# A change to a kernel

A Trainium2 kernel in raw Bass for eight cores. Each change is traced through the code before it is run; then its result is given, and at the end why.

## The inputs

From the reference program:

~~~python
D_MODEL = 2048
BATCH = 4
SEQ = 2048
DEPTH = 1
GRID_W = 64
CTX_LEN = 256
HEAD_DIM = 128
N_Q_HEADS = 12
N_KV_HEADS = 4
Q_PER_KV = N_Q_HEADS // N_KV_HEADS
N_FOURIER_GROUPS = 4
FOURIER_GROUP_DIM = 128
ATTN_WIDTH = N_Q_HEADS * HEAD_DIM
KV_WIDTH = N_KV_HEADS * HEAD_DIM
FOURIER_WIDTH = N_FOURIER_GROUPS * FOURIER_GROUP_DIM
IN_WIDTH = ATTN_WIDTH + 2 * KV_WIDTH + FOURIER_WIDTH
MIX_WIDTH = ATTN_WIDTH + FOURIER_WIDTH
D_FF = 4 * D_MODEL
Q_BLOCK = 128
ROPE_THETA = 10000.0
ROPE_AXIS_DIM = HEAD_DIM // 2
N_MOD = 6
EPS = 1e-6
kernel_name = "hybrid_gqa_fourier_dit_prefix_layer"
def setup_inputs(seed: int = 0) -> dict:
    key = jax.random.key(seed)
    ks = jax.random.split(key, 16)
    f32 = jnp.float32
    n = lambda k, shape, s: jax.random.normal(k, shape, f32) * s
    return {
        "x": n(ks[0], (BATCH, SEQ, D_MODEL), 1.0),
        "c": n(ks[1], (BATCH, D_MODEL), 1.0),
        "ctx": n(ks[2], (BATCH, CTX_LEN, D_MODEL), 1.0),
        "c_ctx": n(ks[3], (D_MODEL,), 1.0),
        "w_ada": n(ks[4], (DEPTH, D_MODEL, N_MOD * D_MODEL), D_MODEL ** -0.5),
        "b_ada": n(ks[5], (DEPTH, N_MOD * D_MODEL), 0.02),
        "norm1_g": 1.0 + n(ks[6], (DEPTH, D_MODEL), 0.02),
        "w_in": n(ks[7], (DEPTH, D_MODEL, IN_WIDTH), D_MODEL ** -0.5),
        "q_norm_g": 1.0 + n(ks[8], (DEPTH, HEAD_DIM), 0.02),
        "k_norm_g": 1.0 + n(ks[9], (DEPTH, HEAD_DIM), 0.02),
        "w_fourier": n(ks[10], (DEPTH, N_FOURIER_GROUPS, FOURIER_GROUP_DIM, FOURIER_GROUP_DIM), FOURIER_GROUP_DIM ** -0.5),
        "w_out": n(ks[11], (DEPTH, MIX_WIDTH, D_MODEL), MIX_WIDTH ** -0.5),
        "norm2_g": 1.0 + n(ks[12], (DEPTH, D_MODEL), 0.02),
        "w_mlp1": n(ks[13], (DEPTH, D_MODEL, D_FF), D_MODEL ** -0.5),
        "w_mlp2": n(ks[14], (DEPTH, D_FF, D_MODEL), D_FF ** -0.5),
        "final_norm_g": 1.0 + n(ks[15], (D_MODEL,), 0.02),
    }
~~~

## The kernel

This version passes the check below. Parts that the changes do not touch are left out, as marked.

~~~python
import numpy as np
from contextlib import ExitStack
import concourse.bass as bass
import concourse.mybir as mybir
from concourse.bass_utils import run_bass_kernel_spmd
F32 = mybir.dt.float32
BF16 = mybir.dt.bfloat16
ALU = mybir.AluOpType
AF = mybir.ActivationFunctionType
AX = mybir.AxisListType
D = 2048
SEQ = 2048
BATCH = 4
CTX = 256
NOWN = 1024
HD = 128
NQH = 12
NKV = 4
DFF = 8192
EPS = 1e-6
# ... lines 21 to 24 left out
GH = NQH // NKV
NT = 18
NB = 16
NPAIR = 9
NUNIT = 32
NSTEP = NUNIT * NPAIR
NQK = 42
QKU = [(t, 3) for t in range(NT)] + [(t, cb) for cb in range(3) for t in range(8)]
# ... lines 33 to 56 left out
def attention_plan():
# ... lines 58 to 60 left out
    for k in range(NSTEP):
        ui, pr = divmod(k, NPAIR)
# ... lines 63 to 94 left out
    t6, t7, out = 0, 0, []
    for items in plan:
        row = []
        for it in items:
# ... lines 99 to 105 left out
def build_program():
    nc = bass.Bass("TRN2", target_bir_lowering=False)
    def din(name, shape, dt=F32):
        return nc.dram_tensor(name, list(shape), dt, kind="ExternalInput").ap()
# ... lines 110 to 122 left out
    w1 = din("w1", [D, DFF])
# ... lines 124 to 134 left out
    out_d = nc.dram_tensor("out", [NOWN, D], F32, kind="ExternalOutput").ap()
    with ExitStack() as st:
# ... lines 137 to 147 left out
        def PSB(bank):
            return psum[:, bank * 512:(bank + 1) * 512].bitcast(BF16)
        o = 0
        ident = AV(o, 256, BF16); o += 256
# ... lines 152 to 185 left out
        ADAK = [AV(QT0 + i * 8 * KB, 8 * KB, BF16).rearrange("p (a n) -> p a n", a=2) for i in (2, 0, 1)]
# ... lines 187 to 205 left out
        ON = [AV(H0 + 54 * KB + i * 768, 768, BF16) for i in range(2)]
# ... lines 207 to 214 left out
        ACC = [AV(P0, 8 * KB), AV(P0 + 8 * KB, 8 * KB)] + [AV(QT0 + t * 8 * KB, 8 * KB) for t in range(6)]
# ... lines 216 to 221 left out
        JUNK2 = AV(T0, 4 * KB, BF16)
# ... lines 223 to 229 left out
        FGB = AV(base, 8 * KB)
        JH = AV(base + 8 * KB, 4 * KB, BF16)
        def st3(n):
            return (n % 32) * 3
        def st12(u):
            return 96 + (u % 13) * 12
        def col(c):
            return stat[:, c:c + 1]
        x3 = lambda ap: ap.rearrange("p (h d) -> p h d", h=4)
        x5 = lambda ap: ap.rearrange("p (h a f d) -> p h a f d", h=4, a=2, f=2)
        def sem(name):
            return st.enter_context(nc.semaphore(name))
        l_cc, l_cst, l_ident, l_qkg = sem('l_cc'), sem('l_cst'), sem('l_ident'), sem('l_qkg')
        l_xt = [sem('l_xt%d' % i) for i in range(4)]
        l_ada = [sem('l_ada%d' % i) for i in range(3)]
        l_adk = [sem('l_adk%d' % i) for i in range(3)]
        l_adb = [sem('l_adb%d' % i) for i in range(4)]
        l_wb = [sem('l_wb%d' % i) for i in range(2)]
        l_rope = [sem('l_rope%d' % i) for i in range(7)]
        l_ft, l_alt, l_four, l_selr, l_wof = sem('l_ft'), sem('l_alt'), sem('l_four'), sem('l_selr'), sem('l_wof')
        l_gt = [sem('l_gt%d' % i) for i in range(2)]
        l_acc = [sem('l_acc%d' % i) for i in range(8)]
        l_w2 = [sem('l_w2s%d' % i) for i in range(2)]
        l_fg, s_out = sem('l_fg'), sem('s_out')
        d_init, a_silu = sem('d_init'), sem('a_silu')
        a_xst, d_xn, p_xfl, d_xev = sem('a_xst'), sem('d_xn'), sem('p_xfl'), sem('d_xev')
        p_ada1, d_mrow, p_sel, d_modc, d_gs = sem('p_ada1'), sem('d_mrow'), sem('p_sel'), sem('d_modc'), sem('d_gs')
        p_v, a_vev = sem('p_v'), sem('a_vev')
        d_fold, p_u, a_uf, d_pq = sem('d_fold'), sem('p_u'), sem('a_uf'), sem('d_pq')
        d_shb, p_shk, d_krow = sem('d_shb'), sem('p_shk'), sem('d_krow')
        d_sh, a_sh = sem('d_sh'), sem('a_sh')
        p_qk, a_qst, d_qred, a_ra, d_qrb, d_qcos, d_qctx = (sem('p_qk'), sem('a_qst'), sem('d_qred'), sem('a_ra'), sem('d_qrb'), sem('d_qcos'), sem('d_qctx'))
        g_rope, g_xb, p_qfl, a_qev = sem('g_rope'), sem('g_xb'), sem('p_qfl'), sem('a_qev')
        p_adk, p_vp, d_vrow = sem('p_adk'), sem('p_vp'), sem('d_vrow')
# ... lines 264 to 272 stand in the diff
        NOPEN = 6
        WU_XN = (6, 9, 12, 14)
        FP = ((0, 2), (1, 3), (4, 6), (5, 7))
# ... lines 276 to 283 stand in the diff
            return (18 + n) % 4
        def bank_qk(u):
            return (2 + u) % 4 if u < 4 else u if u < NOPEN else u % 4
        def bank_s(k):
# ... lines 288 to 293 left out
            return {2: 3 + a, 3: 7, 5: 8 + a}[m]
        def norm_ahead(t):
            return ((3,), (), (4,), (5,), (6, 7), (8, 9))[t] if t < 6 else (t + 4,) if t + 4 < NT else ()
# ... lines 297 to 303 stand in the diff
            for jb in range(4):
                ins = e.matmul(PS(bank)[32 * jb:32 * jb + 32, :], lhsT=STP[:, kc, :], rhs=slots[p % len(slots)][:, kc % 2, jb * 512:(jb + 1) * 512],
                               start=kc == 0, stop=kc == 15, skip_group_check=True)
# ... lines 307 to 311 left out
        def pe_flip_x(e, t, b0):
            e.wait_ge(d_xn, t + 1)
            for half in range(2):
# ... lines 315 to 318 left out
                for k8 in range(8):
                    kc = half * 8 + k8
                    ins = e.transpose(out=PSB(b0 + half)[:, k8 * 128:(k8 + 1) * 128], in_=XN[t % 4][:, kc * 128:(kc + 1) * 128], identity=ident)
# ... lines 322 to 330 left out
        def pe_tokens(e):
# ... lines 332 to 343 left out
            for t in range(NT):
# ... lines 345 to 358 left out
        def pe_project_u(e, i, n):
# ... lines 360 to 364 left out
            elif n % 2 == 0:
# ... lines 366 to 389 left out
        def pe_adk(e, tick):
            if tick < 16:
                if tick % 2 == 0:
                    e.wait_ge(l_adk[(tick // 2) % 3], 16 * (tick // 6 + 1))
# ... lines 394 to 396 left out
                if tick % 2:
                    ins.then_inc(p_adk, 1)
# ... lines 399 to 447 left out
        def pe_qk(e):
            pe_k_first(e)
            tick = 2
            for u, (t, cb) in enumerate(QKU):
# ... lines 452 to 454 left out
                if cb < 3 and t == 0:
                    e.wait_ge(l_wb[slot], (80, 48, 96)[cb])
# ... lines 457 to 476 left out
        def pe_scores(e, k):
            ui, pr = divmod(k, NPAIR)
            qt, kh = divmod(ui, NKV)
            b0 = bank_s(k)
            if k == 0:
                e.wait_ge(a_ra, NQK - 2)
                e.wait_ge(a_qev, NT + 1)
# ... lines 484 to 488 left out
            if pr == 0 and qt >= 5:
                e.wait_ge(d_b6, qt - 4)
            for i in range(2):
                ch = pr * 2 + i
                ins = e.matmul(PS(b0 + i)[:, 0:GH * 128].rearrange("p (g n) -> p g n", g=GH), lhsT=kT[:, kh, ch * 128:(ch + 1) * 128],
                               rhs=qT[:, kh * GH:(kh + 1) * GH, qt * 128:(qt + 1) * 128], start=True, stop=True)
            ins.then_inc(p_s, 1)
        def pe_values(e, k):
            ui, pr = divmod(k, NPAIR)
            kh = ui % NKV
            e.wait_ge(a_pt, k + 1)
            if pr == 0 and ui >= 2:
                e.wait_ge(d_on, 2 * (ui - 1))
            if k == 8:
                e.wait_ge(d_b7, 2)
            for i in range(2):
                ch = pr * 2 + i
                for g in range(GH):
                    ins = e.matmul(PS(4 + ui % 2)[:, g * 129:(g + 1) * 129], lhsT=PT[k % 4][:, i, g * 128:(g + 1) * 128], rhs=V1[:, ch, kh, 0:129],
                                   start=ch == 0 and g == 0, stop=ch == 17, skip_group_check=True)
            ins.then_inc(p_pv, 1)
        def pe_ada2(e, what, m, a, t7):
# ... lines 511 to 519 left out
            elif what == 'sel':
                e.wait_ge(d_b7, t7)
                pe_select(e, 7, MODROW2).then_inc(p_b7, 1)
            elif what == 'bc':
# ... lines 524 to 526 left out
        def pe_fourier(e, what, x, g, c, t6):
            if what == 'w':
                if g == 0:
                    e.wait_ge(d_b6, t6)
                    e.wait_ge(l_four, 48)
                ins = e.matmul(PS(6)[:, g * 128:(g + 1) * 128], lhsT=(cc_t, sc_t)[x], rhs=wf_t[:, g, :], start=True, stop=True)
                if g == 3:
                    ins.then_inc(p_b6, 1)
            elif what in ('f', 's'):
                a = 0 if what == 'f' else 1
                if c == 0:
                    e.wait_ge(d_b6, t6)
                    e.wait_ge(l_ft, 16)
                ins = e.matmul(PS(6), lhsT=PQ[:, a, c, g * 128:(g + 1) * 128], rhs=FT[:, c, a, x * 512:(x + 1) * 512], start=c == 0, stop=c == 3 and a == 1)
                if c == 3 and a == 1:
                    ins.then_inc(p_b6, 1)
            elif what == 'x':
                e.wait_ge(l_alt, 16)
                e.matmul(PS(6), lhsT=EXT[:, g * 128:(g + 1) * 128], rhs=ALT[:, x * 512:(x + 1) * 512], start=False, stop=True).then_inc(p_b6, 1)
            else:
                if c == 0:
                    e.wait_ge(d_b6, t6)
                ab = ABT[(x * 4 + g) % 2]
# ... lines 550 to 555 stand in the diff
            pe_scores(e, 1)
            for k in range(NSTEP):
                if k + 2 < NSTEP:
                    pe_scores(e, k + 2)
                pe_values(e, k)
                for it, t6, t7 in PLAN[k]:
                    if it[0] == 'back':
                        if it[1] == NQK - 3:
                            e.wait_ge(a_qev, NQK - 3)
                        else:
                            e.wait_ge(d_b6, t6)
                        pe_qk_flip(e, it[1], 6).then_inc(p_b6, 1)
                    elif it[0] == 'vb':
                        e.wait_ge(d_vrow, 1)
                        e.wait_ge(l_selr, 16)
                        if t7:
                            e.wait_ge(d_b7, t7)
                        e.matmul(PS(7), lhsT=SELR[:, it[1], :], rhs=VROW, start=True, stop=True).then_inc(p_b7, 1)
                    elif it[0] == 'ada':
# ... lines 575 to 586 stand in the diff
                if g == 0 and kp < 4:
                    if kp == 0:
                        e.wait_ge(d_on, 2 * NUNIT)
                        e.wait_ge(d_b7, N7)
                else:
                    e.wait_ge(d_n2e, 8 * g + kp - 3)
                    e.wait_ge(a_n2e, 8 * g + kp - 3)
                for a in range(2):
                    for i in range(4):
                        kc = kp * 2 + a
                        if kp == 0 and a == 0:
                            e.wait_ge(d_n2x, 4 * g + i + 1)
# ... lines 599 to 605 stand in the diff
                    n = cb * 8 + t
                    if t == 0:
# ... lines 608 to 616 stand in the diff
                        pe_n2flip(e, 0, range(4, 8))
        def pe_mlp_up(e, b, j, tgs):
            if j == 0 and tgs[0] == 0:
                e.wait_ge(l_wb[b % 2], 16 * (6 + b // 2) + 48 * (b % 2))
            for tg in tgs:
                n = a_item(b, j, tg)
                if n < 3:
                    e.wait_ge(d_oacc, 2 * (n + (30 if n < 2 else 27)) + 1)
                if n >= 4:
                    e.wait_ge(a_a2, 2 * (n - 4) + 1)
            for kc in range(16):
                for tg in tgs:
                    if b == 0 and j == 0 and kc % 2 == 0:
                        e.wait_ge(d_n2e, 8 * tg + kc // 2 + 1)
                    if b == 0 and j == 0 and kc % 2 == 1:
                        e.wait_ge(a_n2e, 8 * tg + kc // 2 + 1)
                    ins = e.matmul(PS(a_item(b, j, tg) % 4), lhsT=WB[b % 2][:, kc, j * 128:(j + 1) * 128], rhs=h2T[:, kc, tg * 512:(tg + 1) * 512],
# ... lines 634 to 647 stand in the diff
                        e.wait_ge(a_n2e, 16)
                    if n == 0 and idx >= 2:
                        e.wait_ge(d_bacc, 2 * (idx - 2) + ci + 1)
                    ins = e.matmul(PS(b0 + ci), lhsT=A2T[b % 2][:, j, t * 128:(t + 1) * 128], rhs=W2C[b % 2][j][:, cb * 512:(cb + 1) * 512],
                                   start=n == 0, stop=n == len(js) - 1)
                    if n == len(js) - 1:
                        ins.then_inc(p_b, 1)
        def pe_mlp(e):
# ... lines 656 to 663 left out
            for b in range(NB - 2):
                for i in range(16):
                    if i % 4 == 0:
                        pe_mlp_up(e, b + 1, i // 4, (0, 1))
                    pe_mlp_down(e, 16 * b + i, (b,), i // 2, i % 2)
# ... lines 669 to 675 stand in the diff
            e.activation(out=col(c + 1), in_=col(c), func=AF.Ln, scale=1.0 / D, bias=EPS).then_inc(chain, 1)
            e.wait_ge(chain, 3 * k + 2)
            e.activation(out=col(c + 2), in_=col(c + 1), func=AF.Exp, scale=-0.5).then_inc(chain, 1)
        def act_norm_x(e, t):
            e.wait_ge(l_xt[t % 4], xt_done(t))
            act_root(e, XT[t % 4], st3(t), t, a_xst, JUNK1)
# ... lines 682 to 684 left out
        def act_tokens(e):
# ... lines 686 to 691 left out
            for t in range(NT):
# ... lines 693 to 696 left out
            act_v(e, NT - 1)
        def act_shift(e, kc):
            v = hT[:, 0:8, kc, :]
            e.activation(out=v, in_=v, func=AF.Identity, bias=modcol[:, 0, kc, 0:1], scale=1.0).then_inc(a_sh, 1)
# ... lines 701 to 712 left out
        def act_qk_scale(e, u):
# ... lines 714 to 719 left out
            for h in range(4):
                ins = e.activation(out=ra[:, h * 128:(h + 1) * 128], in_=PS(bank_qk(u))[:, h * 128:(h + 1) * 128], func=AF.Copy, scale=col(c + 8 + h))
            ins.then_inc(a_ra, 1)
        def act_qk(e):
            for u, (t, cb) in enumerate(QKU):
# ... lines 725 to 730 left out
                e.activation(out=SQ, in_=PS(bank_qk(u)), func=AF.Square).then_inc(a_qst, 1)
                if u >= 1:
                    act_qk_scale(e, u - 1)
                if u >= 3:
# ... lines 735 to 740 left out
                    if v == NT:
                        e.wait_ge(p_adk, 8)
                    dst = kT[:, :, tv * 128:(tv + 1) * 128] if cv == 3 else qT[:, cv * 4:(cv + 1) * 4, tv * 128:(tv + 1) * 128]
                    e.copy(out=dst, in_=PSB(bank_flip(v))[:, 0:512].rearrange("p (h n) -> p h n", h=4)).then_inc(a_qev, 1)
                e.wait_ge(d_qred, u + 1)
                e.activation(out=stat[:, c + 4:c + 8], in_=stat[:, c:c + 4], func=AF.Ln, scale=1.0 / HD, bias=EPS).then_inc(a_qst, 1)
                e.wait_ge(a_qst, 3 * u + 2)
                e.activation(out=stat[:, c + 8:c + 12], in_=stat[:, c + 4:c + 8], func=AF.Exp, scale=-0.5).then_inc(a_qst, 1)
# ... lines 749 to 752 left out
        def act_attention(e):
            for k in range(NSTEP):
# ... lines 755 to 758 left out
                src = psum[:, b0 * 512:(b0 + 2) * 512].rearrange("p (c n) -> p c n", c=2)[:, :, 0:GH * 128]
                e.activation(out=PT[k % 4], in_=src, func=AF.Exp, scale=SCALE).then_inc(a_pt, 1)
        def act_n2flip(e, g, kps):
            for kp in kps:
                kc = kp * 2 + 1
                e.wait_ge(p_n2, 8 * g + kp + 1)
                e.wait_ge(d_n2e, 8 * g + kp + 1)
                e.activation(out=h2T[:, kc, g * 512:(g + 1) * 512], in_=PSB(4 + kp % 4)[:, 512:1024], func=AF.Identity,
                             scale=gs[:, 2, kc:kc + 1], bias=modcol[:, 3, kc, 0:1]).then_inc(a_n2e, 1)
        def act_output(e):
# ... lines 769 to 776 stand in the diff
                    act_n2flip(e, 0, range(4, 8))
        def act_up(e, b, j, tg):
            n = a_item(b, j, tg)
            r = n % (2 if n < 4 else 4)
            e.wait_ge(p_a, n + 1)
            if n == 2 or n == 3:
                e.wait_ge(a_a2, 2 * (n - 2) + 2)
            if n >= 4:
                e.wait_ge(a_a2, 2 * (n - 4) + 2)
            e.activation(out=RSC[r], in_=PS(n % 4), func=AF.Relu).then_inc(a_a2, 1)
            if b >= 2 and j == 0 and tg == 0:
# ... lines 788 to 793 stand in the diff
            act_n2flip(e, 1, range(0, 4))
            act_up(e, 0, 2, 0)
            act_n2flip(e, 1, range(4, 8))
# ... lines 797 to 799 left out
            e.wait_ge(d_oacc, 64)
            for b in range(1, NB):
                for j in range(4):
                    for tg in range(2):
# ... lines 804 to 819 stand in the diff
            if t >= 4:
                e.wait_ge(p_xfl, 2 * (t - 4) + 2)
            e.tensor_scalar(out=XN[t % 4], in0=XT[t % 4], scalar1=col(c + 2), scalar2=None, op0=ALU.mult).then_inc(d_xn, 1)
        def dve_flip_x(e, t, b0):
            k = 1 if t >= 16 else 0
            for half in range(2):
                e.wait_ge(p_xfl, 2 * t + half + 1)
                e.tensor_tensor(out=hT[:, t, half * 8:(half + 1) * 8, :], in0=PSB(b0 + half).rearrange("p (k n) -> p k n", k=8),
                                in1=gs[:, k, half * 8:(half + 1) * 8].unsqueeze(2).to_broadcast([128, 8, 128]), op=ALU.mult).then_inc(d_xev, 1)
        def dve_columns(e, m, bank, done):
            e.tensor_tensor(out=modcol[:, m].rearrange("p (j q) r -> p q j r", q=4), in0=PS(bank)[:, 0:32].rearrange("p (q j r) -> p q j r", q=4, j=4),
                            in1=bcol[:, m].rearrange("p (j q) -> p q j", q=4).unsqueeze(3).to_broadcast([128, 4, 4, 2]), op=ALU.add).then_inc(done, 1)
        def dve_gs(e, k, m, r, gcol):
            e.scalar_tensor_tensor(out=gs[:, k, :], in0=modcol[:, m, :, r], scalar=1.0, in1=gcol, op0=ALU.add, op1=ALU.mult).then_inc(d_gs, 1)
        def dve_tokens(e):
# ... lines 835 to 841 left out
            e.scalar_tensor_tensor(out=sgn, in0=ident[:, 2:3], scalar=-1.0, in1=ident[:, 65:66], op0=ALU.mult, op1=ALU.subtract).then_inc(d_init, 1)
            e.wait_ge(d_init, 6)
            e.tensor_tensor(out=sgn, in0=sgn, in1=ident[:, 97:98], op=ALU.subtract).then_inc(d_init, 1)
# ... lines 845 to 858 left out
            for t in range(NT):
# ... lines 860 to 863 left out
        def dve_fold(e, i):
            t = (i // 4) * 8 + i % 4
            e.scalar_tensor_tensor(out=VT[i], in0=hT[:, t + 4], scalar=fcol[:, 16:17],
                                   in1=hT[:, t], op0=ALU.mult, op1=ALU.add).then_inc(d_fold, 1)
        def dve_shift(e, kc):
            v = hT[:, 0:8, kc, :]
            e.tensor_scalar(out=v, in0=v, scalar1=modcol[:, 0, kc, 0:1], scalar2=None, op0=ALU.add).then_inc(d_sh, 1)
        def dve_fourier_input(e):
            e.wait_ge(d_xn, NT)
            e.wait_ge(d_xev, 2 * NT)
            dve_fold(e, 0)
            dve_fold(e, 2)
            for c, (n_, m_) in enumerate(FP):
# ... lines 877 to 882 left out
                for v in range(2):
                    ucur = UF[2] if v == 1 and c % 2 == 0 else UF[c % 2]
                    e.scalar_tensor_tensor(out=PQ[:, v, c, :], in0=PS(bank), scalar=fcol[:, c * 4 + v:c * 4 + v + 1], in1=ucur,
                                           op0=ALU.mult, op1=ALU.add).then_inc(d_pq, 1)
                if c == 0:
                    e.tensor_copy(out=UFX, in_=PS(bank)[0:1, :]).then_inc(d_pq, 1)
        def dve_k_first(e):
# ... lines 890 to 905 left out
            e.scalar_tensor_tensor(out=KROW, in0=KHI, scalar=sgn, in1=PS(6), op0=ALU.mult, op1=ALU.add).then_inc(d_krow, 1)
            e.scalar_tensor_tensor(out=EXT, in0=KHI[0:3, :], scalar=sgn[0:3, :], in1=PS(6)[0:3, :], op0=ALU.mult, op1=ALU.add).then_inc(d_krow, 1)
            e.wait_ge(d_krow, 3)
            e.tensor_copy(out=EXT[0:1, :], in_=UFX).then_inc(d_krow, 1)
        def dve_qk_two(e, u):
            t, cb = QKU[u]
# ... lines 912 to 929 left out
        def dve_qk(e):
            dve_k_first(e)
            tick = 2
            for u, (t, cb) in enumerate(QKU):
                c = st12(u)
                e.wait_ge(a_qst, 3 * u + 1)
                e.tensor_reduce(out=stat[:, c:c + 4], in_=x3(SQ), axis=AX.X, op=ALU.add).then_inc(d_qred, 1)
# ... lines 937 to 941 left out
                for _ in range(K4_TICKS[t] if cb == 3 else 1 if cb == 0 and t >= 1 else 0):
                    if tick == 16:
                        e.wait_ge(p_adk, 8)
# ... lines 945 to 958 left out
        def dve_attention(e):
            for k in range(NSTEP):
                for it, t6, t7 in PLAN[k]:
                    if it[0] == 'back':
                        tv, cv = QKU[it[1]]
                        e.wait_ge(p_b6, t6 + 1)
                        e.tensor_copy(out=qT[:, cv * 4:(cv + 1) * 4, tv * 128:(tv + 1) * 128],
                                      in_=PSB(6)[:, 0:512].rearrange("p (h n) -> p h n", h=4)).then_inc(d_b6, 1)
                    elif it[0] == 'vb':
# ... lines 968 to 970 left out
                        else:
                            for t in (16, 17):
                                ins = e.tensor_tensor(out=V1[:, t, :, 0:128], in0=V1[:, t, :, 0:128], in1=PS(7).rearrange("p (h d) -> p h d", h=NKV), op=ALU.add)
                            ins.then_inc(d_b7, 1)
                    elif it[0] == 'ada':
                        what, m, a = it[1:]
# ... lines 977 to 979 left out
                        elif what == 'sel':
                            e.wait_ge(p_b7, b7_full(m, a))
                            dve_columns(e, m, 7, d_b7)
                        elif what == 'add':
# ... lines 984 to 986 left out
                            e.tensor_tensor(out=g, in0=PS(7), in1=g, op=ALU.add).then_inc(d_b7, 1)
                    elif it[0] == 'four':
                        what, x, g, c = it[1:]
                        if what == 'w' and g == 3:
                            e.wait_ge(p_b6, t6 + 1)
                            e.tensor_copy(out=wcs[:, x * 4:(x + 1) * 4, :], in_=PS(6).rearrange("p (g d) -> p g d", g=4)).then_inc(d_b6, 1)
                        if what == 'x' or (what == 's' and c == 3):
                            e.wait_ge(p_b6, t6 + 1)
                            e.tensor_copy(out=ABT[(x * 4 + g) % 2][:, 0 if what == 'x' else 1, :], in_=PS(6)).then_inc(d_b6, 1)
                        if what == 'o' and c == 1:
                            e.wait_ge(p_b6, t6 + 1)
                            e.tensor_copy(out=mixT[:, 12 + g, x * 512:(x + 1) * 512], in_=PS(6)).then_inc(d_b6, 1)
                    elif it[0] == 'flip':
                        qt, kh = divmod(it[1], NKV)
                        e.wait_ge(p_b6, t6 + 1)
                        e.tensor_copy(out=mixT[:, kh * GH:(kh + 1) * GH, qt * 128:(qt + 1) * 128],
                                      in_=PSB(6)[:, 0:GH * 128].rearrange("p (g n) -> p g n", g=GH)).then_inc(d_b6, 1)
                    elif it[0] == 'norm':
                        ui = it[1]
                        c, kh = st3(18 + ui), ui % NKV
                        o3 = PS(4 + ui % 2)[:, 0:GH * 129].rearrange("p (g d) -> p g d", g=GH)
                        e.wait_ge(p_pv, NPAIR * (ui + 1))
                        e.reciprocal(out=stat[:, c:c + 3].unsqueeze(2), in_=o3[:, :, 128:129]).then_inc(d_on, 1)
                        e.wait_ge(d_on, 2 * ui + 1)
                        if ui == 0:
                            e.wait_ge(d_b7, 1)
                        for g in range(GH):
                            ins = e.scalar_tensor_tensor(out=ON[ui % 2][:, g * 128:(g + 1) * 128], in0=o3[:, g, 0:128], scalar=col(c + g),
                                                         in1=RV[:, kh * 128:(kh + 1) * 128], op0=ALU.mult, op1=ALU.add)
                        ins.then_inc(d_on, 1)
        def dve_n2flip(e, g, kps):
            for kp in kps:
                kc = kp * 2
                e.wait_ge(p_n2, 8 * g + kp + 1)
                e.tensor_scalar(out=h2T[:, kc, g * 512:(g + 1) * 512], in0=PSB(4 + kp % 4)[:, 0:512], scalar1=gs[:, 2, kc:kc + 1],
                                scalar2=modcol[:, 3, kc, 0:1], op0=ALU.mult, op1=ALU.add).then_inc(d_n2e, 1)
        def dve_n2x(e, t):
            e.wait_ge(a_n2, 3 * t + 3)
            e.tensor_scalar(out=XN2[t % 4], in0=ACC[t], scalar1=col(st3(50 + t) + 2), scalar2=None, op0=ALU.mult).then_inc(d_n2x, 1)
        def dve_output(e):
            e.wait_ge(d_b7, N7)
            for cb in range(4):
                ca = slice(cb * 512, (cb + 1) * 512)
                for t in range(8):
                    n = cb * 8 + t
                    e.wait_ge(p_o, n + 1)
                    if n >= 4:
                        e.wait_ge(d_oacc, 2 * (n - 4) + 2)
                    e.tensor_tensor(out=TMPE[n % 4], in0=PS(n % 3), in1=GT1[:, ca], op=ALU.mult).then_inc(d_oacc, 1)
                    e.wait_ge(d_oacc, 2 * n + 1)
                    if cb == 0:
# ... lines 1038 to 1051 stand in the diff
                cb = cp * 2 + ci
                ca = slice(cb * 512, (cb + 1) * 512)
                e.wait_ge(p_b, 2 * idx + ci + 1)
                if idx < 16:
                    e.wait_ge(d_oacc, 64)
# ... lines 1057 to 1084 stand in the diff
            e.dma_start(out=slot, in_=w_ada[p * 256:p * 256 + 256, m * D:(m + 1) * D].rearrange("(a p) n -> p a n", p=128)).then_inc(done, 16)
        def pool_tokens(e):
            e.dma_start(out=ident, in_=ident_d[:, :]).then_inc(l_ident, 16)
            for p in range(8):
                if p >= 3:
                    e.wait_ge(p_ada1, p - 2)
                pool_ada(e, 1, p, ADA1[p % 3], l_ada[p % 3])
            pool_w(e, 0, w_in[:, 4 * 512:5 * 512])
# ... lines 1093 to 1095 left out
            for p in range(8):
# ... lines 1097 to 1099 left out
                if p == 6:
                    e.wait_ge(p_v, NT)
                    pool_w(e, 0, w_in[:, 3 * 512:4 * 512])
                pool_ada(e, 0, p, ADA1[p % 3], l_ada[p % 3])
        def pool_gains(e, u):
            if u < NQK and QKU[u][0] < 16:
# ... lines 1106 to 1109 left out
                e.tensor_tensor(out=ROPE[r % 7], in0=ROPE[r % 7], in1=qkg[:, gi:gi + 2, :], op=ALU.mult).then_inc(g_rope, 1)
        def pool_xb(e, u):
            if QKU[u][0] < 16:
                e.wait_ge(d_qcos, rope_no(u) + 1)
                if u >= 3:
                    e.wait_ge(p_qfl, u - 2)
                e.tensor_tensor(out=XB[u % 3], in0=RA[u % 2], in1=RB[u % 2], op=ALU.add).then_inc(g_xb, 1)
        def pool_qk(e):
# ... lines 1118 to 1124 stand in the diff
                    pool_gains(e, 1)
# ... lines 1126 to 1140 stand in the diff
                    e.dma_start(out=FT, in_=dft_d.rearrange("(c p) a n -> p c a n", p=128)).then_inc(l_ft, 16)
                    e.dma_start(out=ALT, in_=alt_d[:, :]).then_inc(l_alt, 16)
                if t == 7 and cb == 0:
                    e.wait_ge(p_qk, NT + 8)
                    pool_w(e, 1, w_in[:, 1024:1536])
                if t == 7 and cb == 1:
                    e.wait_ge(p_qk, NT + 16)
                    pool_w(e, 0, w_in[:, 4 * 512:5 * 512])
            pool_xb(e, NQK - 1)
        def pool_attention(e):
            for p in range(4):
# ... lines 1152 to 1155 left out
                pool_ada(e, ADAORD[0], p, ADA2[p], l_adb[p])
            for k in range(NSTEP):
                for it, t6, t7 in PLAN[k]:
                    if it[0] == 'ada' and it[1] == 'mm' and it[3] % 2:
                        i = ADAORD.index(it[2]) * 8 + it[3] // 2
                        if i + 4 < 24:
                            e.wait_ge(p_adb, i + 1)
                            pool_ada(e, ADAORD[(i + 4) // 8], (i + 4) % 8, ADA2[i % 4], l_adb[i % 4])
                    if it[0] == 'fetch':
                        e.wait_ge(p_b6, t6)
                        e.dma_start(out=WOF, in_=w_out[:, 0:512].rearrange("(k p) n -> p k n", p=128)).then_inc(l_wof, 16)
        def pool_w2(e, b):
# ... lines 1168 to 1178 stand in the diff
            e.wait_ge(p_adb, 24)
            pool_w(e, 1, w_out[:, 512:1024])
            pool_w(e, 0, w_out[:, 1024:1536])
# ... lines 1182 to 1187 stand in the diff
            pool_w(e, 0, w1[:, 0:512])
            e.wait_ge(p_o, 32)
            pool_w(e, 1, w1[:, 512:1024])
# ... lines 1191 to 1202 stand in the diff
                e.wait_ge(d_xn, t - 3)
            e.dma_start(out=XT[t % 4], in_=src).then_inc(l_xt[t % 4], 16)
        def sp_tokens(e):
            e.dma_start(out=ccol_t, in_=ccol[:, :]).then_inc(l_cc, 16)
# ... lines 1207 to 1220 left out
            for t in range(4, NT):
                sp_x(e, t)
        def sp_rope(e):
            e.wait_ge(p_ada1, 16)
            for u in range(NQK):
                t = QKU[u][0]
                if t < 16:
# ... lines 1228 to 1230 left out
                    if r == 22:
                        e.wait_ge(p_qk, NT)
# ... lines 1233 to 1237 left out
        def sp_attention(e):
            e.wait_ge(d_on, 2 * 3)
            e.dma_start(out=GT1, in_=bgate_d[:, 0, :]).then_inc(l_gt[0], 16)
            e.wait_ge(d_on, 2 * 11)
            e.dma_start(out=GT2, in_=bgate_d[:, 1, :]).then_inc(l_gt[1], 16)
            for k in range(NSTEP):
                for it, t6, t7 in PLAN[k]:
                    if it[0] == 'fetch':
                        e.wait_ge(p_b6, t6)
                        for t in range(2):
                            e.dma_start(out=ACC[t], in_=x_own[t * 128:(t + 1) * 128, :]).then_inc(l_acc[t], 16)
            e.wait_ge(p_pv, NSTEP)
            for t in range(2, 8):
                e.dma_start(out=ACC[t], in_=x_own[t * 128:(t + 1) * 128, :]).then_inc(l_acc[t], 16)
# ... lines 1252 to 1263 stand in the diff
                pe_tokens(e)
                pe_fourier_input(e)
                pe_qk(e)
                pe_attention(e)
# ... lines 1268 to 1270 left out
            def _(e):
# ... lines 1272 to 1278 left out
            def _(e):
# ... lines 1280 to 1286 left out
            def _(e):
# ... lines 1288 to 1292 left out
            def _(e):
# ... lines 1294 to 1308 left out
def _consts():
# ... lines 1310 to 1314 left out
    col = (t % 64).astype(np.float64)
    inv = 10000.0 ** (-np.arange(0, 64, 2, dtype=np.float64) / 64.0)
    ar = row[:, None] * inv[None, :]
    ac = col[:, None] * inv[None, :]
# ... lines 1319 to 1357 left out
def _in_maps(x, c, ctx, c_ctx, w_ada, b_ada, norm1_g, w_in, q_norm_g, k_norm_g, w_fourier,
             w_out, norm2_g, w_mlp1, w_mlp2, final_norm_g):
    K = _consts()
# ... lines 1361 to 1367 left out
    shared = dict(
# ... lines 1369 to 1374 left out
        ident=K['ident'], sel8=K['sel8'], selr=K['selr'], dft_cc=K['cc'], dft_sc=K['sc'],
# ... lines 1376 to 1401 left out
~~~

## The check

Each version is built for the chip and then run in the instruction-level simulator with its race detector on. The run must end, and the outputs must be finite and agree with the reference within bounds. A version can fail by a data race, a semaphore race, a deadlock, NaN or inf, wrong values, a read of memory that it has not written, or a refusal by the build. The simulator fills memory that was never written with NaN and refuses most reads of bytes that still belong to an earlier tile.

## Change 1, to the kernel above

~~~diff
--- before.py
+++ after.py
@@ -264,9 +264,9 @@
         p_s, a_pt, p_pv, d_on = sem('p_s'), sem('a_pt'), sem('p_pv'), sem('d_on')
         p_b6, d_b6, p_b7, d_b7, p_adb = sem('p_b6'), sem('d_b6'), sem('p_b7'), sem('d_b7'), sem('p_adb')
         p_o, d_oacc = sem('p_o'), sem('d_oacc')
-        a_n2, d_n2x, p_n2, d_n2e, a_n2e = sem('a_n2'), sem('d_n2x'), sem('p_n2'), sem('d_n2e'), sem('a_n2e')
+        a_n2a, a_n2, d_n2x, p_n2, d_n2e, a_n2e = sem('a_n2a'), sem('a_n2'), sem('d_n2x'), sem('p_n2'), sem('d_n2e'), sem('a_n2e')
         p_a, a_a2, p_b, d_bacc, g_w2 = sem('p_a'), sem('a_a2'), sem('p_b'), sem('d_bacc'), sem('g_w2')
-        a_fs, d_fst, d_fin = sem('a_fs'), sem('d_fst'), sem('d_fin')
+        a_fs, a_fin, g_fin, d_fin = sem('a_fs'), sem('a_fin'), sem('g_fin'), sem('d_fin')
         PLAN, N6, N7 = attention_plan()
         SHIFT_TICKS = (16, 17)
         U_TICKS = (1, 3, 5, 7)
@@ -276,8 +276,9 @@
         UF_DONE = (2, 3, 5, 6)
         ACT_KC = (1, 3, 5, 7, 9, 11, 13, 15)
         DVE_KC = (0, 2, 4, 6, 8, 10, 12, 14)
-        LATE_FLIPS = {13: (7, 8), 14: (9,), 15: (10, 11), 16: (12,), 17: (13, 14)}
-        K4_TICKS = [0] * 6 + [2 if t in (6, 12) else 1 for t in range(6, NT)]
+        LATE_FLIPS = {6: (0,), 7: (1,), 8: (2,), 9: (3, 4, 5), 10: (6,), 11: (7, 8)}
+        PIECE_AT = {1: 3, 2: 4, 4: 5, 7: 6, 10: 7}
+        K4_TICKS = [0] * 6 + [2 if t in (6, 16) else 1 for t in range(6, NT)]
         def ada1_need(m, p):
             return 16 * ((0 if m == 1 else (3, 3, 2)[p % 3]) + p // 3 + 1)
         def bank_u(n):
@@ -297,7 +298,7 @@
         def flip_ahead(t):
             return ((2,), (), (3,), (4,), (5,), (6, 7))[t] if t < 6 else (t + 2,) if t + 2 < NT else ()
         def flips_behind(u):
-            return (u - 6,) if u < 13 else LATE_FLIPS[u] if u < 18 else (u - 3,)
+            return LATE_FLIPS[u] if u < 12 else (u - 3,)
         def xt_done(t):
             return 16 * (t // 4 + 1)
         def pe_modulation(e, m, kc, bank, slots, p):
@@ -550,6 +551,12 @@
                 ins = e.matmul(PS(6), lhsT=wcs[:, 4 * c + g, :], rhs=ab[:, c, :], start=c == 0, stop=c == 1)
                 if c == 1:
                     ins.then_inc(p_b6, 1)
+        def pe_attention_flip(e, ui, t6):
+            e.wait_ge(d_b6, t6)
+            e.wait_ge(d_on, 2 * ui + 2)
+            for g in range(GH):
+                ins = e.transpose(out=PSB(6)[:, g * 128:(g + 1) * 128], in_=ON[ui % 2][:, g * 128:(g + 1) * 128], identity=ident)
+            ins.then_inc(p_b6, 1)
         def pe_attention(e):
             pe_scores(e, 0)
             pe_value_row(e)
@@ -575,12 +582,8 @@
                         pe_ada2(e, it[1], it[2], it[3], t7)
                     elif it[0] == 'four':
                         pe_fourier(e, it[1], it[2], it[3], it[4], t6)
-                    elif it[0] == 'flip':
-                        e.wait_ge(d_b6, t6)
-                        e.wait_ge(d_on, 2 * it[1] + 2)
-                        for g in range(GH):
-                            ins = e.transpose(out=PSB(6)[:, g * 128:(g + 1) * 128], in_=ON[it[1] % 2][:, g * 128:(g + 1) * 128], identity=ident)
-                        ins.then_inc(p_b6, 1)
+                    elif it[0] == 'flip' and it[1] < NUNIT - 1:
+                        pe_attention_flip(e, it[1], t6)
         def pe_n2flip(e, g, kps):
             for kp in kps:
                 bank = 4 + kp % 4
@@ -599,7 +602,7 @@
                         ins = e.transpose(out=PSB(bank)[:, (a * 4 + i) * 128:(a * 4 + i + 1) * 128], in_=XN2[i][:, kc * 128:(kc + 1) * 128], identity=ident)
                 ins.then_inc(p_n2, 1)
         def pe_output(e):
-            e.wait_ge(d_b6, N6)
+            e.wait_ge(d_b6, N6 - 1)
             for cb in range(4):
                 wv, ws, need = ((WOF, l_wof, 16), (WB[1], l_wb[1], 112), (WB[0], l_wb[0], 80), (WB[1], l_wb[1], 128))[cb]
                 for t in range(8):
@@ -608,9 +611,13 @@
                         e.wait_ge(ws, need)
                     if n >= 3:
                         e.wait_ge(d_oacc, 2 * (n - 3) + 1)
+                    if n == 7:
+                        e.wait_ge(d_b6, N6)
                     for mc in range(16):
                         ins = e.matmul(PS(n % 3), lhsT=mixT[:, mc, t * 128:(t + 1) * 128], rhs=wv[:, mc, :], start=mc == 0, stop=mc == 15)
                     ins.then_inc(p_o, 1)
+                    if n == 0:
+                        pe_attention_flip(e, NUNIT - 1, N6 - 1)
                     if cb == 3 and t == 5:
                         pe_n2flip(e, 0, range(0, 4))
                     if cb == 3 and t == 6:
@@ -634,14 +641,14 @@
                                    start=kc == 0, stop=kc == 15)
                     if kc == 15:
                         ins.then_inc(p_a, 1)
-        def pe_mlp_down(e, idx, bs, t, cp):
+        def pe_mlp_down(e, idx, bs, t, cp, one_by_one=False):
             js = [(b, j) for b in bs for j in range(4)]
             b0 = 4 + (idx % 2) * 2
-            for n, (b, j) in enumerate(js):
+            for c2, n, (b, j) in [(c2, n, bj) for c2 in range(2 if one_by_one else 1) for n, bj in enumerate(js)]:
                 if t == 0 and cp == 0:
                     e.wait_ge(a_a2, 2 * a_item(b, j, 1) + 2)
                     e.wait_ge(g_w2, 4 * b + j + 1)
-                for ci in range(2):
+                for ci in ((c2,) if one_by_one else (0, 1)):
                     cb = cp * 2 + ci
                     if n == 0 and idx < 2:
                         e.wait_ge(d_n2e, 16)
@@ -669,7 +676,7 @@
             for j in range(4):
                 pe_mlp_up(e, NB - 1, j, (0, 1))
             for i in range(16):
-                pe_mlp_down(e, 16 * (NB - 2) + i, (NB - 2, NB - 1), i // 2, i % 2)
+                pe_mlp_down(e, 16 * (NB - 2) + i, (NB - 2, NB - 1), i // 2, i % 2, i == 15)
         def act_root(e, src, c, k, chain, junk):
             e.activation(out=junk, in_=src, func=AF.Square, accum_out=col(c)).then_inc(chain, 1)
             e.wait_ge(chain, 3 * k + 1)
@@ -769,8 +776,20 @@
             e.wait_ge(d_b7, N7)
             e.wait_ge(d_gs, 3)
             for t in range(8):
+                c = st3(42 + t)
+                e.wait_ge(d_oacc, 2 * (16 + t) + 2)
+                e.activation(out=JUNK2[:, 0:1536], in_=ACC[t][:, 0:1536], func=AF.Square, accum_out=col(c)).then_inc(a_n2a, 1)
+                e.wait_ge(a_n2a, 2 * t + 1)
+                e.activation(out=col(c + 1), in_=col(c), func=AF.Identity, scale=1.0 / D, bias=EPS).then_inc(a_n2a, 1)
+            for t in range(8):
+                c, c1 = st3(50 + t), st3(42 + t) + 1
                 e.wait_ge(d_oacc, 2 * (24 + t) + 2)
-                act_root(e, ACC[t], st3(50 + t), t, a_n2, JUNK2)
+                e.activation(out=JUNK2[:, 1536:2048], in_=ACC[t][:, 1536:2048], func=AF.Square, accum_out=col(c)).then_inc(a_n2, 1)
+                e.wait_ge(a_n2a, 2 * t + 2)
+                e.wait_ge(a_n2, 3 * t + 1)
+                e.activation(out=col(c + 1), in_=col(c), func=AF.Ln, scale=1.0 / D, bias=col(c1)).then_inc(a_n2, 1)
+                e.wait_ge(a_n2, 3 * t + 2)
+                e.activation(out=col(c + 2), in_=col(c + 1), func=AF.Exp, scale=-0.5).then_inc(a_n2, 1)
                 if t == 5:
                     act_n2flip(e, 0, range(0, 4))
                 if t == 6:
@@ -788,6 +807,11 @@
                 e.wait_ge(p_b, 32 * (b - 1))
             e.wait_ge(a_a2, 2 * n + 1)
             e.activation(out=A2T[b % 2][:, j, tg * 512:(tg + 1) * 512], in_=RSC[r], func=AF.Square).then_inc(a_a2, 1)
+        def act_square(e, t, lo, hi, quarter, c, done):
+            e.wait_ge(d_bacc, 2 * (16 * (NB - 2) + 2 * t) + quarter + (2 if lo == 0 else 1))
+            if done:
+                e.wait_ge(a_fs, done)
+            e.activation(out=JH[:, lo:hi], in_=ACC[t][:, lo:hi], func=AF.Square, accum_out=col(c)).then_inc(a_fs, 1)
         def act_mlp(e):
             act_up(e, 0, 0, 0)
             act_up(e, 0, 1, 0)
@@ -804,16 +828,31 @@
                         act_up(e, b, j, tg)
             for t in range(8):
                 c, c2 = st3(58 + 2 * t), st3(59 + 2 * t)
-                for cp in range(2):
-                    hs = slice(cp * 1024, (cp + 1) * 1024)
-                    e.wait_ge(d_bacc, 2 * (16 * (NB - 2) + 2 * t + cp) + 2)
-                    if t or cp:
-                        e.wait_ge(a_fs, 4 * t if cp == 0 else 4 * t + 1)
-                    e.activation(out=JH[:, hs], in_=ACC[t][:, hs], func=AF.Square, accum_out=col(c2 + cp)).then_inc(a_fs, 1)
-                e.wait_ge(d_fst, t + 1)
-                e.activation(out=col(c + 1), in_=col(c), func=AF.Ln, scale=1.0 / D, bias=EPS).then_inc(a_fs, 1)
-                e.wait_ge(a_fs, 4 * t + 3)
+                n = 5 * t
+                act_square(e, t, 0, 1024, 0, c2, n)
+                e.wait_ge(a_fs, n + 1)
+                e.activation(out=col(c), in_=col(c2), func=AF.Identity, scale=1.0 / D, bias=EPS).then_inc(a_fs, 1)
+                last, rest = c2 + 1, c
+                if t < 7:
+                    act_square(e, t, 1024, 2048, 3, c2 + 1, n + 2)
+                else:
+                    act_square(e, t, 1024, 1536, 2, c2 + 1, n + 2)
+                    e.wait_ge(a_fs, n + 3)
+                    e.activation(out=col(st3(74)), in_=col(c2 + 1), func=AF.Identity, scale=1.0 / D, bias=col(c)).then_inc(a_fs, 1)
+                    last, rest, n = c2 + 2, st3(74), n + 2
+                    act_square(e, t, 1536, 2048, 3, c2 + 2, n + 2)
+                e.wait_ge(a_fs, n + 3)
+                e.activation(out=col(c + 1), in_=col(last), func=AF.Ln, scale=1.0 / D, bias=col(rest)).then_inc(a_fs, 1)
+                e.wait_ge(a_fs, n + 4)
                 e.activation(out=col(c + 2), in_=col(c + 1), func=AF.Exp, scale=-0.5).then_inc(a_fs, 1)
+                if t == 6:
+                    e.wait_ge(a_fs, n + 5)
+                    e.activation(out=ACC[6][:, 1024:2048], in_=ACC[6][:, 1024:2048], func=AF.Copy, scale=col(c + 2)).then_inc(a_fin, 1)
+            e.wait_ge(a_fs, 42)
+            for q in range(2):
+                qs = slice(q * 512, (q + 1) * 512)
+                e.wait_ge(g_fin, 2 + q)
+                e.activation(out=ACC[7][:, qs], in_=ACC[7][:, qs], func=AF.Copy, scale=col(st3(72) + 2)).then_inc(a_fin, 1)
         def dve_norm_x(e, t):
             c = st3(t)
             e.wait_ge(a_xst, 3 * t + 3)
@@ -1038,14 +1077,17 @@
                         e.wait_ge(l_acc[t], 16)
                     e.tensor_tensor(out=ACC[t][:, ca], in0=ACC[t][:, ca], in1=TMPE[n % 4], op=ALU.add).then_inc(d_oacc, 1)
                     if cb == 3:
+                        if 1 <= t <= 4:
+                            dve_n2x(e, t - 1)
                         if t == 5:
                             dve_n2flip(e, 0, range(0, 4))
                         if t == 6:
                             dve_n2flip(e, 0, range(4, 8))
                             dve_n2x(e, 4)
                             dve_n2x(e, 5)
-                        if t not in (4, 5):
-                            dve_n2x(e, t)
+                        if t == 7:
+                            dve_n2x(e, 6)
+                            dve_n2x(e, 7)
         def dve_down(e, idx, t, cp):
             b0 = 4 + (idx % 2) * 2
             for ci in range(2):
@@ -1057,28 +1099,28 @@
                 else:
                     e.wait_ge(d_bacc, 2 * (idx - 16) + ci + 1)
                 e.tensor_tensor(out=ACC[t][:, ca], in0=PS(b0 + ci), in1=ACC[t][:, ca], op=ALU.add).then_inc(d_bacc, 1)
-        def dve_finish(e, t):
-            c = st3(58 + 2 * t)
-            e.wait_ge(a_fs, 4 * t + 4)
-            if t == 0:
+        def dve_finish(e, t, lo, hi):
+            e.wait_ge(a_fs, 5 * t + 5 if t < 7 else 42)
+            if t == 0 and lo == 0:
                 e.wait_ge(l_fg, 16)
-            for h in range(2):
-                hs = slice(h * 1024, (h + 1) * 1024)
-                e.scalar_tensor_tensor(out=ACC[t][:, hs], in0=ACC[t][:, hs], scalar=col(c + 2), in1=FGB[:, hs], op0=ALU.mult, op1=ALU.mult).then_inc(d_fin, 1)
+            e.scalar_tensor_tensor(out=ACC[t][:, lo:hi], in0=ACC[t][:, lo:hi], scalar=col(st3(58 + 2 * t) + 2), in1=FGB[:, lo:hi],
+                                   op0=ALU.mult, op1=ALU.mult).then_inc(d_fin, 1)
         def dve_mlp(e):
             dve_n2flip(e, 1, range(0, 8))
             for b in range(NB - 2):
                 for i in range(16):
                     dve_down(e, 16 * b + i, i // 2, i % 2)
             for t in range(8):
-                c, c2 = st3(58 + 2 * t), st3(59 + 2 * t)
-                for cp in range(2):
-                    dve_down(e, 16 * (NB - 2) + 2 * t + cp, t, cp)
-                e.wait_ge(a_fs, 4 * t + 2)
-                e.tensor_tensor(out=col(c), in0=col(c2), in1=col(c2 + 1), op=ALU.add).then_inc(d_fst, 1)
-                if t >= 1:
-                    dve_finish(e, t - 1)
-            dve_finish(e, 7)
+                if t == 7:
+                    dve_finish(e, 6, 0, 1024)
+                dve_down(e, 16 * (NB - 2) + 2 * t, t, 0)
+                if 1 <= t < 7:
+                    dve_finish(e, t - 1, 0, 1024)
+                dve_down(e, 16 * (NB - 2) + 2 * t + 1, t, 1)
+                if 1 <= t < 7:
+                    dve_finish(e, t - 1, 1024, 2048)
+            dve_finish(e, 7, 1024, 1536)
+            dve_finish(e, 7, 1536, 2048)
         def pool_w(e, s, src):
             e.dma_start(out=WB[s], in_=src.rearrange("(k p) n -> p k n", p=128)).then_inc(l_wb[s], 16)
         def pool_ada(e, m, p, slot, done):
@@ -1118,7 +1160,6 @@
             for p in range(3):
                 e.wait_ge(p_u, (3, 7, 8)[p])
                 pool_ada(e, 4, p, ADAK[p], l_adk[p])
-            tick = 0
             for u, (t, cb) in enumerate(QKU):
                 if u == 0:
                     pool_gains(e, 0)
@@ -1126,15 +1167,13 @@
                 pool_gains(e, u + 2)
                 if u >= 1:
                     pool_xb(e, u - 1)
-                if u == 1:
+                if u in PIECE_AT:
+                    p = PIECE_AT[u]
+                    e.wait_ge(p_adk, p - 2)
+                    pool_ada(e, 4, p, ADAK[p % 3], l_adk[p % 3])
+                if u == 3:
                     e.wait_ge(p_shk, 1)
                     pool_w(e, 1, w_in[:, 0:512])
-                for _ in range(2 if u == 1 else K4_TICKS[t] if cb == 3 else 0):
-                    p = tick // 2
-                    if tick % 2 and p + 3 < 8:
-                        e.wait_ge(p_adk, p + 1)
-                        pool_ada(e, 4, p + 3, ADAK[p % 3], l_adk[p % 3])
-                    tick += 1
                 if u == NT - 1:
                     e.wait_ge(p_qk, NT)
                     pool_w(e, 0, w_in[:, 512:1024])
@@ -1168,11 +1207,11 @@
             r0 = b * 512
             if b % 2 == 0:
                 e.dma_start(out=W2S0, in_=w2[r0:r0 + 512, :].rearrange("(a p) n -> p a n", p=128)).then_inc(l_w2[0], 16)
-                e.wait_ge(l_w2[0], 16 * (b // 2 + 1))
             else:
                 e.dma_start(out=W2S1, in_=w2[r0:r0 + 384, :].rearrange("(a p) n -> p a n", p=128)).then_inc(l_w2[1], 16)
                 e.dma_start(out=W2C[1][3], in_=w2[r0 + 384:r0 + 512, :]).then_inc(l_w2[1], 16)
-                e.wait_ge(l_w2[1], 32 * (b // 2 + 1))
+        def pool_gate(e, b):
+            e.wait_ge(l_w2[b % 2], (16, 32)[b % 2] * (b // 2 + 1))
             for j in range(4):
                 e.tensor_tensor(out=W2C[b % 2][j], in0=W2C[b % 2][j], in1=GT2, op=ALU.mult).then_inc(g_w2, 1)
         def pool_mlp(e):
@@ -1182,6 +1221,7 @@
             e.wait_ge(p_o, 8)
             e.wait_ge(d_b7, N7)
             pool_w2(e, 0)
+            pool_gate(e, 0)
             e.wait_ge(p_o, 16)
             pool_w(e, 1, w_out[:, 1536:2048])
             e.wait_ge(p_o, 24)
@@ -1191,12 +1231,21 @@
             e.wait_ge(d_oacc, 64)
             e.wait_ge(a_n2, 22)
             e.wait_ge(p_n2, 16)
-            pool_w2(e, 1)
-            for b in range(2, NB):
-                e.wait_ge(p_a, 8 * (b - 1))
-                pool_w(e, b % 2, w1[:, b * 512:(b + 1) * 512])
-                e.wait_ge(p_b, 32 * (b - 1))
+            for b in range(1, NB):
+                if b >= 2:
+                    e.wait_ge(p_b, 32 * (b - 1))
                 pool_w2(e, b)
+                if b + 1 < NB:
+                    e.wait_ge(p_a, 8 * b)
+                    pool_w(e, (b + 1) % 2, w1[:, (b + 1) * 512:(b + 2) * 512])
+                pool_gate(e, b)
+            e.wait_ge(a_fin, 1)
+            e.wait_ge(l_fg, 16)
+            e.tensor_tensor(out=ACC[6][:, 1024:2048], in0=ACC[6][:, 1024:2048], in1=FGB[:, 1024:2048], op=ALU.mult).then_inc(g_fin, 1)
+            e.wait_ge(a_fs, 36)
+            for q in range(2):
+                qs = slice(q * 512, (q + 1) * 512)
+                e.tensor_tensor(out=ACC[7][:, qs], in0=ACC[7][:, qs], in1=FGB[:, qs], op=ALU.mult).then_inc(g_fin, 1)
         def sp_x(e, t):
             src = x_own[t * 128:(t + 1) * 128, :] if t < 8 else x_oth[(t - 8) * 128:(t - 7) * 128, :] if t < 16 else ctx_in[(t - 16) * 128:(t - 15) * 128, :]
             if t >= 4:
@@ -1252,12 +1301,19 @@
         def sp_mlp(e):
             e.wait_ge(p_a, 8 * (NB - 1))
             e.dma_start(out=FGB, in_=fg_d[:, :]).then_inc(l_fg, 16)
-            for t in range(8):
+            for t in range(7):
                 for h in range(2):
                     hs = slice(h * 1024, (h + 1) * 1024)
-                    e.wait_ge(d_fin, 2 * t + h + 1)
+                    if t == 6 and h == 1:
+                        e.wait_ge(g_fin, 1)
+                    else:
+                        e.wait_ge(d_fin, 2 * t + h + 1)
                     e.dma_start(out=out_d[t * 128:(t + 1) * 128, hs], in_=ACC[t][:, hs]).then_inc(s_out, 16)
-            e.wait_ge(s_out, 16 * 16)
+            for q, done, need in ((2, d_fin, 14), (0, a_fin, 2), (3, d_fin, 15), (1, a_fin, 3)):
+                qs = slice(q * 512, (q + 1) * 512)
+                e.wait_ge(done, need)
+                e.dma_start(out=out_d[7 * 128:8 * 128, qs], in_=ACC[7][:, qs]).then_inc(s_out, 16)
+            e.wait_ge(s_out, 16 * 18)
         with nc.Block() as block:
             @block.tensor
             def _(e):
~~~

### Trace

1. The hunks in diff order.
- Semaphores: `a_n2a`, `a_fin`, `g_fin` are new; `d_fst` goes.
- Tables: `LATE_FLIPS`, `PIECE_AT`, `K4_TICKS`, `flips_behind` set the order of K flips and ada pieces (`ADAK`, `l_adk`, `p_adk`).
- The attention flip of unit 31 moves into `pe_output` (bank 6, `mixT`, `p_b6`/`d_b6`).
- `pe_mlp_down` gets `one_by_one` for the last call.
- `act_output` splits the norm-2 square into 1536 and 512 columns (`JUNK2`, stat columns).
- `act_mlp` splits the final sums and scales parts of ACC[6] and ACC[7]; `dve_output`, `dve_finish`, `dve_mlp` are reordered.
- `pool_qk`, `pool_w2`/`pool_gate` and the `pool_mlp` loop are reordered, and Pool multiplies by FGB.
- `sp_mlp` waits on three semaphores and counts 18 stores.

2. Ticks. `K4_TICKS` sums to 14 for t=6..17 (two at 6 and 16). With the starting `tick = 2` that is 16 by the end of cb 3, as before. On PE, `p_adk` reaches 1 in the first part if ticks 0 and 1 run in `pe_k_first` (body left out). It reaches 2 at u=6, 3 at 8, 4 at 10, 5 at 12, 6 at 14, 7 at 16, 8 at 17.
Pieces on Pool: u=1 piece 3 waits 1; u=2 piece 4 waits 2; u=4 piece 5 waits 3; u=7 piece 6 waits 4; u=10 piece 7 waits 5. Piece p overwrites slot p%3, last used by piece p-3, whose completion is `p_adk >= p-2`. The write-after-read order holds.

3. Can Pool, blocked at u=2 until PE reaches u=6, block PE? Pool runs `pool_xb(e, u - 1)` before the piece, so XB 0 and 1 exist. PE flips 0 at u=6, and its projection 6 goes to bank 2, held by unit 0. PE u=8 flips 2, whose XB comes at Pool u=3, before the wait at u=4. PE u=9 flips 3, 4, 5; XB 5 comes at Pool u=6, after piece 5 waited on `p_adk` 3 (PE u=8). PE u=10 flips 6, XB at Pool u=7 ahead of that piece. PE u=11 flips 7 and 8, XB at Pool 8 and 9; Pool 7 needed only PE u=10. PE u=12 flips 9, XB at Pool u=10 before the wait for PE u=12's tick. No cycle.
PE's data in time: tick 6 (u=9) needs piece 3, tick 8 (u=11) piece 4, tick 10 (u=13) piece 5, tick 12 (u=15) piece 6, tick 14 (u=16) piece 7. Each is issued earlier.

4. Flip coverage: 0,1,2,(3,4,5),6,(7,8), then u=12 gives 9. Contiguous. `LATE_FLIPS[u]` has no key below 6; the caller's guard is left out, but the old `(u - 6,)` also made sense only from 6. The ScalarE side works at a lag of three by its `if u >= 3`: scale 5 precedes evacuation 3, scale 8 precedes evacuation 6. Thus ra for flips 5 and 8 needs only flips 2 and 5. The bank of a flip and its waits are left out; with two banks, flip 5 needs evacuation 3 and flip 8 evacuation 6, both reachable; even one bank would not close a cycle, since evacuation 7 follows only `p_qk` 11.
The `WB[1]` load moves from u=1 to u=3; its reader is u=18 behind `l_wb`.

5. Flip 31 in `pe_output`. PE waits `d_b6, N6 - 1`, runs n=0, then transposes ON[1] after `d_on` 64. DVE's item waits for the PE flip, and DVE's norm 31 needs only `p_pv` 288, already issued. PE n=0..2 needs nothing from `dve_output`, so no deadlock, provided flip 31 is the last bank-6 item; `attention_plan` is partly left out, but unit 31's norm can only follow the last step.
Are banks 0 to 2 free for n=0? `pe_values` at k=287 waits `a_pt` 288, so every Exp has finished reading scores. Does n=0 read bytes being written? Flip 31 has qt=7 and writes columns 896 to 1023; n=0..6 read columns up to 895, and n=7 waits `d_b6, N6`. Pool's `p_o` 8 therefore still implies the flip's evacuation. Bank 6 is next used by `pe_n2flip` at n=29, later. Closed.

6. Last `pe_mlp_down`, idx 239: the comprehension runs ci=0 for n=0..7, then ci=1. Each has its own `start`/`stop` and bank (6, 7), with the `d_bacc` wait at n=0. `p_b` still rises to 479 and then 480 in ci order.

7. `act_output`. First loop: wait `d_oacc` 34+2t means n=16+t is added, so columns 0:1536 of ACC[t] are final; DVE's cb=3 adds touch 1536:2048 only. Columns st3(42..49) are 30..53, st3(50..57) are 54..77: disjoint. The earlier owner, attention norm (st3(18+ui)), lies before `d_oacc` on DVE. Ln takes sum/D plus (sum/D + EPS), the right mean. `a_n2` keeps three per t, so 3t+3 and Pool's 22 keep their meaning.
Is `JUNK2` written too early now? Something alive in n=16..23 but dead by n=24 would matter, such as WB[0]. But WB[0] is reloaded from `p_o` 24 while the old code wrote JUNK2, so an overlap there would already have raced. Likely not the case.

8. DVE at cb=3: n2x 0..3 run at t=1..4. ACT t=3 needs `d_oacc` 56 (n=27), so n2x(3) at n=28 is served. PE's flips at n=29 need `d_n2x` 4. DVE's flips 0..3 at t=5 need those. ACT t=5 needs 60, reached before DVE's flips; ACT then supplies `a_n2e` for PE kp=4. n2x(4), n2x(5) follow `p_n2` 8, which frees XN2; n2x(6), n2x(7) follow n=31 with `d_oacc` 64. No cycle.

9. Final sums. t<7 gives five increments of `a_fs`: square, Identity, square, Ln, Exp. t=0 ends at 5, t=6 at 35. t=7: 36, 37, 38 (columns 1024:1536, `d_bacc` 479), 39, 40 (`d_bacc` 480), 41, 42. `n + 2` shifts n to 37, so waits 39, 40, 41 match. st3(74) is column 30, last read in step 7. c2+2 is column 29, inside st3(73). JH is rewritten only after the previous square's count.

10. Row tiles 6 and 7. ACC[6] upper half: ACT Copy after `a_fs` 35 gives `a_fin` 1; Pool multiplies, `g_fin` 1; SP stores. DVE touches only 0:1024 there. ACC[7] lower half: Pool waits `a_fs` 36, the end of the square's read, multiplies, `g_fin` 2 and 3; ACT waits those and `a_fs` 42, scales, `a_fin` 2 and 3. DVE finishes 1024:1536 and 1536:2048. All are SBUF operands, so GpSimd's ban on PSUM, which the Trainium skill's GPSIMD page states, is not touched.
`d_fin`: 12 after t=5, 13 for t=6, then 14 and 15; SP expects exactly these. Stores: 14 + 4 = 18.
DVE's `dve_finish(6)` before `dve_down(7)` needs `a_fs` 35, which needs only tile 6's sums. No cycle.

11. Pool MLP loop. At b: `p_b` 32(b-1) frees W2C[b%2] (downs up to b-2), then `p_a` 8b frees WB slot (b+1)%2, then the gate. Does the gate's delay starve PE? Ups of b-1 interleave with down b-2, whose gate ran two trips earlier, and use w1 block b-1 loaded at trip b-2. For b=14: `p_a` 112 needs ups through 13, during down 12. For b=15: `p_b` 448 needs downs through 13; PE then runs up 15 and the joint downs, gated at trips 14 and 15. `l_w2` counts are unchanged (16 or 32 per use), and the next load of a slot follows its gate.

12. Nothing found breaks order or arithmetic. The riskiest new access is PE reading `mixT` in `pe_output` while DVE still writes unit 31, closed by the disjoint columns up to n=6 and by `if n == 7: e.wait_ge(d_b6, N6)`. The residue is the left-out flip banks and the plan's tail. The forecast is a pass.

Verdict before the run: it passes the check (chance of passing: 82 in 100).

### Result

The version passed the check.

## Why change 1 passed

A near version deadlocked:

~~~text
DeadlockException: Deadlock detected!
simulate(): machine quiescent with 5 timeline(s) still parked — deadlock:
  Core 0: PL waits for PE, PE waits for PL.
  Core 0: PL is stuck at I-16503 (EventSemaphore, just before kernel.py:1127): p_adk (Sem179) is 4 and must be >= 5. PE I-1380 (Matmult, kernel.py:306) would add 1, but comes 8 instructions after I-1372, where PE is stuck; 3 more instructions would add to it.
  Core 0: PE is stuck at I-1372 (EventSemaphore, just before kernel.py:389): g_xb (Sem176) is 9 and must be >= 10. PL I-16509 (TensorTensor, kernel.py:1158) would add 1, but comes 6 instructions after I-16503, where PL is stuck; 30 more instructions would add to it.
[cut]
~~~

From that version to this one:

~~~diff
--- before.py
+++ after.py
@@ -278,5 +278,5 @@
         DVE_KC = (0, 2, 4, 6, 8, 10, 12, 14)
         LATE_FLIPS = {6: (0,), 7: (1,), 8: (2,), 9: (3, 4, 5), 10: (6,), 11: (7, 8)}
-        PIECE_AT = {1: 3, 2: 4, 4: 5, 7: 6, 9: 7}
+        PIECE_AT = {1: 3, 2: 4, 4: 5, 7: 6, 10: 7}
         K4_TICKS = [0] * 6 + [2 if t in (6, 16) else 1 for t in range(6, NT)]
         def ada1_need(m, p):
~~~

The place most easily broken is the Pool queue in `pool_qk`, where the ada prefetch, now placed by `PIECE_AT`, sits among the `pool_xb` calls. Pool executes its waits in order, so a prefetch blocked on `p_adk` also holds back every later XB add, and PE needs those XB tiles for its flips.

Piece 7 waits for `p_adk` 5. PE gives that count in the ada tick of its u=12, which comes after flip 9 (`flips_behind` gives u - 3). Flip 9 needs `g_xb` 10, the tenth XB add, which Pool makes by `pool_xb(e, u - 1)` at u=10.

With `PIECE_AT` holding `10: 7`, that add precedes the wait. The near version held `9: 7`. There Pool at u=9 has made XB 0 to 8 and parks on "p_adk (Sem179) is 4 and must be >= 5". PE is parked on "g_xb (Sem176) is 9 and must be >= 10", eight instructions before the matmul that would give the count. Neither can move. The one differing line is `PIECE_AT`, and the rule comes from the code's queue order and the message: a wait must not stand ahead of an instruction that its own release needs.

The trace in hindsight. The forecast was right. Step 3 decided it: "XB at Pool u=10 before the wait for PE u=12's tick" is exactly the order that the near version lacks. The counts of step 2 recompute: 16 ticks, `p_adk` 4 after u=10 and 5 after u=12, which agrees with the message.

Step 2 took the first two ticks from `pe_k_first`, step 4 the flip caller's guard and bank waits, and step 5 the tail of `attention_plan`, all left out. Step 7's JUNK2 argument was an inference about an unprinted overlap. The pass settles these doubts for the simulator only; no chip run is shown.

To carry over. When prefetches move among compute on one in-order queue, check for each new wait that the instruction releasing it needs nothing the waiting queue issues only after that wait.
